# A change to a kernel

A Trainium2 kernel in raw Bass for eight cores. Each change is traced through the code before it is run; then its result is given, and at the end why.

## The inputs

From the reference program:

~~~python
D_MODEL = 1024
BATCH = 4
SEQ = 8192
DEPTH = 1
RET_HEADS = 4
RET_DK = 128
RET_DV = 256
RET_CHUNK = 128
SWA_HEADS = 8
SWA_KV_HEADS = 2
SWA_DH = 64
WINDOW = 128
D_FF = 4 * D_MODEL
EPS = 1e-6
RET_QK = RET_HEADS * RET_DK
RET_V = RET_HEADS * RET_DV
SWA_Q = SWA_HEADS * SWA_DH
SWA_KV = SWA_KV_HEADS * SWA_DH
IN_SPLITS = (RET_QK, RET_QK, RET_V, RET_V, SWA_Q, SWA_KV, SWA_KV, D_MODEL, D_MODEL)
D_IN = sum(IN_SPLITS)
SPLIT_IDX = tuple(int(i) for i in np.cumsum(IN_SPLITS)[:-1])
def setup_inputs(seed: int = 0) -> dict:
    key = jax.random.key(seed)
    ks = jax.random.split(key, 13)
    f32 = jnp.float32
    def dense(k, fan_in, fan_out):
        return jax.random.normal(k, (DEPTH, fan_in, fan_out), f32) * (fan_in ** -0.5)
    def gain(k):
        return 1.0 + 0.02 * jax.random.normal(k, (DEPTH, D_MODEL), f32)
    return {
        "x": jax.random.normal(ks[0], (BATCH, SEQ, D_MODEL), f32),
        "pre_mix_norm": gain(ks[1]),
        "w_in": dense(ks[2], D_MODEL, D_IN),
        "w_ret_out": dense(ks[3], RET_V, D_MODEL),
        "w_swa_out": dense(ks[4], SWA_Q, D_MODEL),
        "w_out": dense(ks[5], D_MODEL, D_MODEL),
        "sinks": 0.5 * jax.random.normal(ks[6], (DEPTH, SWA_HEADS), f32),
        "post_mix_norm": gain(ks[7]),
        "pre_mlp_norm": gain(ks[8]),
        "w_up": dense(ks[9], D_MODEL, D_FF),
        "w_down": dense(ks[10], D_FF, D_MODEL),
        "post_mlp_norm": gain(ks[11]),
    }
~~~

## The kernel

This version passes the check below. Parts that the changes do not touch are left out, as marked.

~~~python
import numpy as np
import ml_dtypes
import concourse.bass as bass
import concourse.mybir as mybir
from concourse.bass_utils import run_bass_kernel_spmd
F32 = mybir.dt.float32
BF16 = mybir.dt.bfloat16
ALU = mybir.AluOpType
AF = mybir.ActivationFunctionType
D = 1024
EPS = 1e-6
# ... lines 12 to 19 stand in the diff
    C = 128
    lg = np.log(1.0 - np.exp2(-5.0 - np.arange(H, dtype=np.float64)))
    i = np.arange(C, dtype=np.float64)
    dk = 128.0 ** -0.5
# ... lines 24 to 37 left out
    for g in range(2):
        for r in range(4):
            sl = slopes[g * 4 + r]
# ... lines 41 to 47 left out
    ident = np.eye(128, dtype=np.float32).astype(ml_dtypes.bfloat16)
    return dict(
# ... lines 50 to 54 left out
        c_ident=ident,
    ), cd
class Sb:
    def __init__(self, nc):
        self.nc = nc
        self.off = 16384 + 256
        self.n = 0
    def __call__(self, shape, dtype, name):
        nb = 4 if dtype == F32 else 2
        for s in shape[1:]:
            nb *= s
        t = self.nc.alloc_sbuf_tensor_at("%s_%d" % (name, self.n), list(shape), dtype, offset=self.off)
        self.n += 1
# ... lines 68 to 73 stand in the diff
    nc = bass.Bass("TRN2", target_bir_lowering=False)
    _, cd = _consts(True)
    Tn = NT * 128
    def din(name, shape, dt=F32):
        return nc.dram_tensor(name, list(shape), dt, kind="ExternalInput").ap()
    x_d = din("x", [Tn, D])
    xp_d = din("xprev", [NP * 128, D])
    w_in_d = din("w_in", [D, 5888])
    w_ro_d = din("w_ret_out", [1024, D])
    w_so_d = din("w_swa_out", [512, D])
    w_o_d = din("w_out", [D, D])
    w_up_d = din("w_up", [D, 4096])
    w_dn_d = din("w_down", [4096, D])
    g_pre_d = din("pre_mix_norm", [1, D])
    g_pm_d = din("post_mix_norm", [1, D])
    g_pl_d = din("pre_mlp_norm", [1, D])
    g_pml_d = din("post_mlp_norm", [1, D])
# ... lines 91 to 97 left out
    out_d = nc.dram_tensor("out", [Tn, D], F32, kind="ExternalOutput").ap()
    xT_d = nc.dram_tensor("xT_s", [NT, 128, 8 * 128], BF16, kind="Internal").ap()
    retT_d = nc.dram_tensor("retT_s", [NT, 128, 8 * 128], BF16, kind="Internal").ap()
    swaT_d = nc.dram_tensor("swaT_s", [NT, 128, 4 * 128], BF16, kind="Internal").ap()
    sem = nc.alloc_semaphore
    bank = [nc.alloc_psum_tensor("bank%d" % i, [128, 512], F32) for i in range(8)]
    bankh = [b[:].bitcast(BF16) for b in bank]
# ... lines 105 to 112 stand in the diff
    c_gq = sb([128, 512], F32, "c_gq")
    c_kd = sb([128, 512], F32, "c_kd")
    c_e = sb([128, 2048], F32, "c_e")
    c_e0 = sb([128, 1024], F32, "c_e0")
# ... lines 117 to 121 left out
    xin = sb.ring(4, [128, D], F32, "xin")
    xs = sb.ring(2, [128, D], BF16, "xs")
# ... lines 124 to 142 left out
    gst = sb.ring(2, [128, 4, 6], F32, "gnst")
    gmv = sb.ring(2, [128, 4, 2], F32, "gnmv")
    grs = sb.ring(2, [128, 4], F32, "gnrs")
    gnb = sb.ring(2, [128, 4], F32, "gnnb")
# ... lines 147 to 185 stand in the diff
    ld_xin = [sem("ld_xin%d" % i) for i in range(4)]
    po_init = sem("po_init")
    ac_sk8 = sem("ac_sk8")
    ve_sink = sem("ve_sink")
    ac_ss, ac_rs, ve_rc, ve_xs = sem("ac_ss"), sem("ac_rs"), sem("ve_rc"), sem("ve_xs")
    pe_tr, ac_xT = sem("pe_tr"), sem("ac_xT")
    pe_qr, pe_kr, pe_qs, pe_ksvs, pe_krt, pe_v, pe_g = [sem("pe_" + n) for n in ("qr", "kr", "qs", "ksvs", "krt", "v", "g")]
    ac_qr, ve_qd, ve_kr, ac_qs, ve_ks, ve_vs, ve_kd, ac_v, ve_v, ac_g = [
        sem(n) for n in ("ac_qr", "ve_qd", "ve_kr", "ac_qs", "ve_ks", "ve_vs", "ve_kd", "ac_v", "ve_v", "ac_g")]
    pe_rs, ve_pt, pe_ss, ac_es, po_p = sem("pe_rs"), sem("ve_pt"), sem("pe_ss"), sem("ac_es"), sem("po_p")
    pe_o, ve_bs, ve_ba, ac_gr, ve_g1, ve_g2, ac_on, ve_ret = [
        sem(n) for n in ("pe_o", "ve_bs", "ve_ba", "ac_gr", "ve_g1", "ve_g2", "ac_on", "ve_ret")]
    pe_kv, ve_S, ac_sb = sem("pe_kv"), sem("ve_S"), sem("ac_sb")
    pe_sw, ve_dn, ve_d2, ve_sw = sem("pe_sw"), sem("ve_dn"), sem("ve_d2"), sem("ve_sw")
    pe_rt, ve_rT = sem("pe_rt"), sem("ve_rT")
# ... lines 201 to 227 stand in the diff
        e.wait_ge(ac_on, 4 * NT)
        e.wait_ge(ve_rT, NT)
        e.wait_ge(ve_sw, NT)
        e.wait_ge(po_p, 4 * NT)
        for i in range(2):
            e.wait_ge(st_swaT[i], 16 * (NT // 2))
# ... lines 234 to 249 stand in the diff
                                   identity=ident[:])
            ins.then_inc(done, 1)
        def tr(i):
# ... lines 253 to 258 left out
        def tok(i, c0, n, b, off, done):
            for k in range(8):
                ins = pe.matmul(bank[b][:, off:off + n], lhsT=xT[i % 3][:, k, :], rhs=winA[:, k, c0:c0 + n],
                                start=(k == 0), stop=(k == 7))
            if done is not None:
                ins.then_inc(done, 1)
        def feat(i, c0, nt, b, done):
            for t in range(nt):
                for k in range(8):
                    ins = pe.matmul(bank[b][:, t * 128:(t + 1) * 128], lhsT=winA[:, k, c0 + t * 128:c0 + (t + 1) * 128],
                                    rhs=xT[i % 3][:, k, :], start=(k == 0), stop=(k == 7))
            if done is not None:
                ins.then_inc(done, 1)
# ... lines 272 to 322 left out
        def scores(c):
# ... lines 324 to 329 left out
            for h in range(4):
                ins = pe.matmul(bank[0][:, h * 128:(h + 1) * 128], lhsT=krT[c % 2][:, h, :], rhs=qrT[c % 2][:, h, :],
# ... lines 332 to 354 left out
        def o_gn(c):
# ... lines 356 to 361 left out
            for h in range(4):
# ... lines 363 to 371 left out
                ins = pe.matmul(dst, lhsT=qdT[c % 2][:, h, :], rhs=Sbf[c % 2][:, h * 256:(h + 1) * 256],
# ... lines 373 to 375 left out
        def kv(i):
# ... lines 377 to 379 left out
            for h in range(4):
# ... lines 381 to 392 left out
                ins = pe.matmul(bank[2 + h // 2][:, (h % 2) * 256:(h % 2 + 1) * 256],
# ... lines 394 to 397 left out
        def swaout(c):
# ... lines 399 to 408 left out
            for g in range(2):
# ... lines 410 to 412 left out
                for blk in range(2):
                    ins = pe.matmul(bank[5][g * 64:(g + 1) * 64, :], lhsT=ones64[:], rhs=pT[g * 2 + blk][:],
# ... lines 415 to 426 left out
        for i in range(NI):
# ... lines 428 to 438 left out
                if c >= 1:
                    ret_tr(c - 1)
            else:
# ... lines 442 to 448 stand in the diff
            act.wait_ge(ld_xin[i % 4], 16 * (i // 4 + 1))
            if i >= 2:
                act.wait_ge(pe_tr, i - 1)
            act.activation(out=xs[i % 2][:], in_=xin[i % 4][:], func=AF.Square,
                           accum_out=fss[i % 4][:, 0:1]).then_inc(ac_ss, 1)
            act.wait_ge(ac_ss, i + 1)
            act.activation(out=frs[i % 4][:, 0:1], in_=fss[i % 4][:, 0:1], func=AF.Sqrt, scale=1.0 / D,
                           bias=epst[:, 0:1]).then_inc(ac_rs, 1)
        def tr(i):
# ... lines 458 to 465 left out
            act.copy(out=xT[i % 3][:], in_=bankh[5][:, 0:1024].rearrange("p (k t) -> p k t", k=8)).then_inc(ac_xT, 1)
# ... lines 467 to 494 left out
        def o_gn(c):
            act.wait_ge(ve_ba, 4 * c + 4)
            act.activation(out=grs[c % 2][:], in_=gmv[c % 2][:, :, 1], func=AF.Sqrt,
                           bias=epst[:, 0:1]).then_inc(ac_gr, 1)
# ... lines 499 to 501 left out
            for h in range(4):
                act.activation(out=on[c % 2][:, h * 256:(h + 1) * 256],
                               in_=bank[h // 2][:, (h % 2) * 256:(h % 2 + 1) * 256], func=AF.Identity,
                               bias=gnb[c % 2][:, h:h + 1], scale=grs[c % 2][:, h:h + 1]).then_inc(ac_on, 1)
# ... lines 506 to 530 left out
    def dve_first(dve):
        dve.wait_ge(ac_sk8, 1)
        for g in range(2):
            for r in range(4):
                dve.tensor_copy(out=sinkc[g * 64:(g + 1) * 64, r * 128:(r + 1) * 128],
# ... lines 536 to 542 stand in the diff
            dve.wait_ge(ve_rc, i + 1)
            dve.scalar_tensor_tensor(out=xs[i % 2][:], in0=xin[i % 4][:], scalar=frs[i % 4][:, 1:2], in1=gpre[:],
                                     op0=ALU.mult, op1=ALU.mult).then_inc(ve_xs, 1)
        def proj(i):
            c = i - NP
            if c >= 0:
# ... lines 549 to 551 left out
                dve.tensor_tensor(out=qdT[c % 2][:].rearrange("p h t -> p (h t)"), in0=bank[5][:], in1=c_gq[:],
                                  op=ALU.mult).then_inc(ve_qd, 1)
# ... lines 554 to 576 left out
        def o_gn(c):
            st, mv, rsd, nb = gst[c % 2], gmv[c % 2], grs[c % 2], gnb[c % 2]
# ... lines 579 to 640 left out
                swaout(c)
                if c >= 1:
                    ret_tr(c - 1)
# ... lines 644 to 649 stand in the diff
                pool.dma_start(out=winA[:, k, c0:c1], in_=w_in_d[k * 128:(k + 1) * 128, c0:c1]).then_inc(s, 16)
        for k in range(8):
            for t4 in range(4):
                pool.dma_start(
                    out=winA[:, k, 3072 + t4 * 128:3072 + (t4 + 1) * 128].rearrange("p (g d) -> p g d", g=2, d=64),
                    in_=w_in_d[k * 128:(k + 1) * 128, 3072:3584].rearrange("p (g t d) -> p t g d", g=2, t=4, d=64)[:, t4]
                ).then_inc(ld_qs, 16)
        pool.memset(ones64[:], 1.0).then_inc(po_init, 1)
        pool.memset(S[:], 0.0).then_inc(po_init, 1)
        pool.memset(Sbf[0][:], 0.0).then_inc(po_init, 1)
        pool.wait_ge(ld_const, 16 * 7)
        for c in range(NT):
            for j in range(4):
# ... lines 663 to 670 left out
                pool.tensor_tensor(out=pT[j][:], in0=es[j % 2][:], in1=ec, op=ALU.mult).then_inc(po_p, 1)
    def sp_first(sp):
        for t_, d_ in ((c_dt, c_dt_d), (c_gq, c_gq_d), (c_kd, c_kd_d), (c_e, c_e_d), (c_e0, c_e0_d), (ident, c_id_d)):
            sp.dma_start(out=t_[:], in_=d_[:, :]).then_inc(ld_const, 16)
        sp.dma_start(out=gpre[:], in_=g_pre_d[0:1, :].partition_broadcast(128)).then_inc(ld_const, 16)
        sp.dma_start(out=sk8[:], in_=sinks_d[0:1, :].partition_broadcast(128)).then_inc(ld_sk8, 16)
        def load(i):
            src = xp_d[i * 128:(i + 1) * 128, :] if i < NP else x_d[(i - NP) * 128:(i - NP + 1) * 128, :]
            if i >= 4:
                sp.wait_ge(ve_xs, i - 3)
            sp.dma_start(out=xin[i % 4][:], in_=src).then_inc(ld_xin[i % 4], 16)
        def stores(i):
            c = i - NP
            if c >= 0:
                sp.wait_ge(ve_sw, c + 1)
                sp.dma_start(out=swaT_d[c], in_=swaT[c % 2][:]).then_inc(st_swaT[c % 2], 16)
                sp.wait_ge(ac_xT, i + 1)
                sp.dma_start(out=xT_d[c], in_=xT[i % 3][:].rearrange("p k t -> p (k t)")).then_inc(st_xT[c % 3], 16)
                if c >= 1:
                    sp.wait_ge(ve_rT, c)
                    sp.dma_start(out=retT_d[c - 1], in_=retT[(c - 1) % 2][:].rearrange("p k t -> p (k t)")
                                 ).then_inc(st_retT[(c - 1) % 2], 16)
        for i in range(3):
            load(i)
        for i in range(NI):
            if i >= 1:
                stores(i - 1)
            if i + 3 < NI:
                load(i + 3)
        stores(NI - 1)
        sp.wait_ge(ve_rT, NT)
        c = NT - 1
# ... lines 703 to 838 stand in the diff
            pool.dma_start(out=wso[g * 64:(g + 1) * 64, :, :],
# ... lines 840 to 895 stand in the diff
        for g in range(1, NG):
# ... lines 897 to 917 stand in the diff
                    pe.wait_ge(ld_wup[ft // 8], 16 * 8)
                if n >= 3:
                    pe.wait_ge(ac_rr, n - 2)
                for k in range(8):
                    ins = pe.matmul(bank[n % 3][:, 0:256], lhsT=wup[:, k, ft * 128:(ft + 1) * 128],
                                    rhs=cxT[g % 2][:, k, :], start=(k == 0), stop=(k == 7))
                ins.then_inc(pe_up, 1)
        def down(g):
# ... lines 926 to 1051 stand in the diff
            pe_first(pe)
            pe_second(pe)
            pe_third(pe)
        @block.scalar
# ... lines 1056 to 1117 left out
~~~

## The check

Each version is built for the chip and then run in the instruction-level simulator with its race detector on. The run must end, and the outputs must be finite and agree with the reference within bounds. A version can fail by a data race, a semaphore race, a deadlock, NaN or inf, wrong values, a read of memory that it has not written, or a refusal by the build. The simulator fills memory that was never written with NaN and refuses most reads of bytes that still belong to an earlier tile.

## Change 1, to the kernel above

~~~diff
--- before.py
+++ after.py
@@ -12,8 +12,7 @@
 NT = 32
 NP = 32
 NI = NT + NP
-NG = NT // 4
-NGC = NT // 2
+NG = NT // 2
 QR, KR, VR, GR, QS, KS, VS = 0, 512, 1024, 2048, 3072, 3584, 3712
 def _consts(first_half):
     H = 4
@@ -68,6 +67,11 @@
         self.off += (nb + 31) // 32 * 32
         assert self.off <= 229376, ("SBUF overflow", self.off)
         return t
+    def at(self, off, shape, dtype, name):
+        keep, self.off = self.off, off
+        t = self(shape, dtype, name)
+        self.off = keep
+        return t
     def ring(self, n, shape, dtype, name):
         return [self(shape, dtype, name) for _ in range(n)]
 def build():
@@ -105,8 +109,10 @@
     sb = Sb(nc)
     ident = sb([128, 128], BF16, "ident")
     epst = sb([128, 1], F32, "eps")
+    nhalf = sb([128, 1], F32, "nhalf")
     junk = sb([128, 1024], BF16, "junk")
     base = sb.off
+    top = 229376
     winA = sb([128, 8, 3840], BF16, "winA")
     gpre = sb([128, D], F32, "gpre")
     c_dt = sb([128, 512], F32, "c_dt")
@@ -147,39 +153,42 @@
     fss = sb.ring(4, [128, 4], F32, "fss")
     frs = sb.ring(4, [128, 4], F32, "frs")
     sb.off = base
+    wup = sb([128, 8, 4096], BF16, "wup")
+    wb = sb.off
     wro = sb([128, 8, 1024], BF16, "wro")
     wso = sb([128, 4, 1024], BF16, "wso")
     wg = sb([128, 8, 2048], BF16, "wg")
     wo = sb([128, 8, 1024], BF16, "wo")
-    gpm = sb([128, D], F32, "gpm")
-    xTg = sb.ring(2, [128, 8, 512], BF16, "xTg")
-    retTg = sb.ring(2, [128, 8, 512], BF16, "retTg")
-    swaTg = sb.ring(2, [128, 4, 512], BF16, "swaTg")
+    mT = sb.ring(2, [128, 8, 256], BF16, "mT")
+    bw = sb.off
+    gpl = sb.at(top - 8192, [128, D], F32, "gpl")
+    gpml = sb.at(top - 4096, [128, D], F32, "gpml")
+    sb.off = bw
+    xTg = sb.ring(2, [128, 2, 8, 128], BF16, "xTg")
+    retTg = sb.ring(2, [128, 2, 8, 128], BF16, "retTg")
+    swaTg = sb.ring(2, [128, 2, 4, 128], BF16, "swaTg")
     sgr = sb.ring(2, [128, 512], F32, "sgr")
     sgs = sb.ring(2, [128, 512], F32, "sgs")
     t1 = sb.ring(2, [128, 512], F32, "t1")
     t2 = sb.ring(2, [128, 512], F32, "t2")
-    mT = sb.ring(2, [128, 8, 512], BF16, "mT")
-    xres = sb.ring(3, [128, D], F32, "xres")
-    xo = sb.ring(2, [128, D], F32, "xo")
+    gpm = sb([128, D], F32, "gpm")
+    xres = sb.ring(2, [128, D], F32, "xres")
+    btmp = sb([128, 2, 512], F32, "btmp")
     bss = sb.ring(4, [128, 4], F32, "bss")
-    brs = sb.ring(4, [128, 4], F32, "brs")
-    sb.off = base
-    wup = sb([128, 8, 4096], BF16, "wup")
+    assert sb.off <= top - 8192
+    sb.off = wb
     wdn = sb([128, 32, 1024], BF16, "wdn")
-    gpl = sb([128, D], F32, "gpl")
-    gpml = sb([128, D], F32, "gpml")
-    cxin = sb.ring(2, [128, D], F32, "cxin")
+    uT = sb([128, 32, 256], BF16, "uT")
+    assert sb.off == bw
+    cx = sb.ring(5, [128, D], F32, "cx")
+    rr = sb.ring(2, [128, 256], F32, "rr")
     cxs = sb.ring(2, [128, D], BF16, "cxs")
     cxT = sb.ring(2, [128, 8, 256], BF16, "cxT")
-    rr = sb.ring(2, [128, 256], F32, "rr")
-    uT = sb([128, 32, 256], BF16, "uT")
-    cxres = sb.ring(2, [128, D], F32, "cxres")
-    cxo = sb.ring(2, [128, D], F32, "cxo")
+    cx += sb.ring(3, [128, D], F32, "cx")
+    ctmp = sb([128, 2, 512], F32, "ctmp")
     css = sb.ring(4, [128, 4], F32, "css")
-    crs = sb.ring(4, [128, 4], F32, "crs")
     dss = sb.ring(4, [128, 4], F32, "dss")
-    drs = sb.ring(4, [128, 4], F32, "drs")
+    assert sb.off <= top - 8192
     ld_const = sem("ld_const")
     ld_sk8 = sem("ld_sk8")
     ld_kr, ld_vr, ld_ksvs, ld_qr, ld_gr, ld_qs = [sem("ld_w_" + n) for n in ("kr", "vr", "ksvs", "qr", "gr", "qs")]
@@ -201,27 +210,25 @@
     st_swaT = [sem("st_swaT%d" % i) for i in range(2)]
     st_xT = [sem("st_xT%d" % i) for i in range(3)]
     st_retT = [sem("st_retT%d" % i) for i in range(2)]
-    ld_wro, ld_wso, ld_wg, ld_wo, ld_gpm = [sem("ld_" + n) for n in ("wro", "wso", "wg", "wo", "gpm")]
+    ld_wro, ld_wso, ld_wg, ld_wo, ld_gb = [sem("ld_" + n) for n in ("wro", "wso", "wg", "wo", "gb")]
     ld_bx = [sem("ld_bx%d" % i) for i in range(2)]
     ld_br = [sem("ld_br%d" % i) for i in range(2)]
     ld_bs = [sem("ld_bs%d" % i) for i in range(2)]
-    ld_xres = [sem("ld_xres%d" % i) for i in range(3)]
+    ld_xres = [sem("ld_xres%d" % i) for i in range(2)]
     st_x1 = [sem("st_x1_%d" % i) for i in range(2)]
     pe_yr, pe_ys, pe_gr, pe_gs, pe_z = sem("pe_yr"), sem("pe_ys"), sem("pe_gr"), sem("pe_gs"), sem("pe_z")
     ac_sgr, ac_sgs, ve_t1, ve_t2, po_m = sem("ac_sgr"), sem("ac_sgs"), sem("ve_t1"), sem("ve_t2"), sem("po_m")
-    ac_bs, ve_bsum, ac_brs, ve_brc, ve_xo, po_xo = [
-        sem(n) for n in ("ac_bs", "ve_bsum", "ac_brs", "ve_brc", "ve_xo", "po_xo")]
+    ac_bs, po_bsum, po_bms, po_brs, ve_btmp, ve_x1 = [
+        sem(n) for n in ("ac_bs", "po_bsum", "po_bms", "po_brs", "ve_btmp", "ve_x1")]
     ld_wup = [sem("ld_wup%d" % i) for i in range(4)]
-    ld_wdn = [sem("ld_wdn%d" % i) for i in range(4)]
-    ld_gc = sem("ld_gc")
-    ld_cx = [sem("ld_cx%d" % i) for i in range(2)]
-    ld_cr = [sem("ld_cr%d" % i) for i in range(2)]
-    st_out = [sem("st_out%d" % i) for i in range(2)]
-    ac_css, ac_crs, ve_crc, ve_cxs, pe_ctr, ac_cxT = [
-        sem(n) for n in ("ac_css", "ac_crs", "ve_crc", "ve_cxs", "pe_ctr", "ac_cxT")]
+    ld_wdn = [sem("ld_wdn%d" % i) for i in range(8)]
+    ld_cx = [sem("ld_cx%d" % i) for i in range(8)]
+    st_out = [sem("st_out%d" % i) for i in range(8)]
+    ac_css, po_cms, po_crs, ve_cxs, pe_ctr, ve_cxT = [
+        sem(n) for n in ("ac_css", "po_cms", "po_crs", "ve_cxs", "pe_ctr", "ve_cxT")]
     pe_up, ac_rr, po_u, pe_dn = sem("pe_up"), sem("ac_rr"), sem("po_u"), sem("pe_dn")
-    ac_ds, ve_dsum, ac_drs, ve_drc, ve_co, po_co = [
-        sem(n) for n in ("ac_ds", "ve_dsum", "ac_drs", "ve_drc", "ve_co", "po_co")]
+    ac_ds, po_dsum, po_dms, po_drs, ve_ctmp, ve_co = [
+        sem(n) for n in ("ac_ds", "po_dsum", "po_dms", "po_drs", "ve_ctmp", "ve_co")]
     def after_first(e):
         e.wait_ge(pe_rt, NT)
         e.wait_ge(ac_sb, NT + 1)
@@ -234,16 +241,9 @@
             e.wait_ge(st_retT[i], 16 * (NT // 2))
         for i in range(3):
             e.wait_ge(st_xT[i], 16 * len(range(i, NT, 3)))
-    def after_second(e):
-        e.wait_ge(pe_z, 2 * NT)
-        e.wait_ge(ac_brs, NT)
-        e.wait_ge(ve_xo, 2 * NT)
-        e.wait_ge(po_xo, NT)
-        for i in range(2):
-            e.wait_ge(st_x1[i], 16 * (NT // 2))
     def pe_first(pe):
         pe.wait_ge(ld_const, 16 * 7)
-        pe.wait_ge(po_init, 4)
+        pe.wait_ge(po_init, 5)
         def transposes(b, src, done):
             for k in range(8):
                 ins = pe.transpose(out=bankh[b][:, k * 128:(k + 1) * 128], in_=src[:, k * 128:(k + 1) * 128],
@@ -442,7 +442,7 @@
                 kv(i)
         ret_tr(NT - 1)
     def act_first(act):
-        act.wait_ge(po_init, 4)
+        act.wait_ge(po_init, 5)
         act.wait_ge(ld_sk8, 16)
         act.activation(out=sk8[:], in_=sk8[:], func=AF.Exp).then_inc(ac_sk8, 1)
         def norm(i):
@@ -536,7 +536,7 @@
                                 in_=sk8[g * 64:(g + 1) * 64, g * 4 + r:g * 4 + r + 1].to_broadcast([64, 128])
                                 ).then_inc(ve_sink, 1)
         dve.wait_ge(ld_const, 16 * 7)
-        dve.wait_ge(po_init, 4)
+        dve.wait_ge(po_init, 5)
         def norm(i):
             dve.wait_ge(ac_rs, i + 1)
             dve.reciprocal(out=frs[i % 4][:, 1:2], in_=frs[i % 4][:, 0:1]).then_inc(ve_rc, 1)
@@ -644,6 +644,7 @@
         ret_tr(NT - 1)
     def pool_first(pool):
         pool.memset(epst[:], EPS).then_inc(po_init, 1)
+        pool.memset(nhalf[:], -0.5).then_inc(po_init, 1)
         for (s, c0, c1) in ((ld_kr, 512, 1024), (ld_vr, 1024, 2048), (ld_ksvs, 3584, 3840), (ld_qr, 0, 512),
                             (ld_gr, 2048, 3072)):
             for k in range(8):
@@ -703,136 +704,132 @@
         sp.dma_start(out=retT_d[c], in_=retT[c % 2][:].rearrange("p k t -> p (k t)")).then_inc(st_retT[c % 2], 16)
     def pe_second(pe):
         after_first(pe)
-        pe.wait_ge(ld_wro, 16 * 8)
-        pe.wait_ge(ld_wso, 16 * 2)
-        pe.wait_ge(ld_wg, 16 * 16)
-        def merge(g, dt):
-            n = 8 * g + dt
-            b = 4 * (dt % 2)
+        def fill(b, w, c0, kk, src, done):
+            for t in range(2):
+                for k in range(kk):
+                    ins = pe.matmul(bank[b][:, t * 256:(t + 1) * 256].rearrange("p (c t) -> p c t", c=2),
+                                    lhsT=w[:, k, c0 + t * 128:c0 + (t + 1) * 128], rhs=src[:, :, k, :],
+                                    start=(k == 0), stop=(k == kk - 1))
+            ins.then_inc(done, 1)
+        def merge(g, j):
+            n = 4 * g + j
             r = g % 2
-            dsl = slice(dt * 128, (dt + 1) * 128)
-            dsl2 = slice(1024 + dt * 128, 1024 + (dt + 1) * 128)
-            if dt in (2, 3) and g >= 1:
-                pe.wait_ge(ve_xo, 2 * (4 * (g - 1) + 2 * (dt % 2)) + 4)
-            if dt >= 2 or g >= 1:
-                pe.wait_ge(ve_t2, n - 1)
-                pe.wait_ge(ac_sgs, n - 1)
-            if dt == 0:
-                pe.wait_ge(ld_br[r], 16 * 4 * (g // 2 + 1))
-            for k in range(8):
-                ins = pe.matmul(bank[b][:], lhsT=wro[:, k, dsl], rhs=retTg[r][:, k, :], start=(k == 0), stop=(k == 7))
-            ins.then_inc(pe_yr, 1)
-            if dt == 0:
-                pe.wait_ge(ld_bs[r], 16 * 4 * (g // 2 + 1))
-            for k in range(4):
-                ins = pe.matmul(bank[b + 1][:], lhsT=wso[:, k, dsl], rhs=swaTg[r][:, k, :], start=(k == 0), stop=(k == 3))
-            ins.then_inc(pe_ys, 1)
-            if dt == 0:
-                pe.wait_ge(ld_bx[r], 16 * 4 * (g // 2 + 1))
-            for k in range(8):
-                ins = pe.matmul(bank[b + 2][:], lhsT=wg[:, k, dsl], rhs=xTg[r][:, k, :], start=(k == 0), stop=(k == 7))
-            ins.then_inc(pe_gr, 1)
-            for k in range(8):
-                ins = pe.matmul(bank[b + 3][:], lhsT=wg[:, k, dsl2], rhs=xTg[r][:, k, :], start=(k == 0), stop=(k == 7))
-            ins.then_inc(pe_gs, 1)
+            if n == 0:
+                pe.wait_ge(ld_wg, 16 * 16)
+            if j == 0:
+                pe.wait_ge(ld_bx[r], 32 * (g // 2 + 1))
+            if n >= 1:
+                pe.wait_ge(ac_sgr, n)
+            fill(0, wg, j * 256, 8, xTg[r], pe_gr)
+            if n >= 1:
+                pe.wait_ge(ac_sgs, n)
+            fill(1, wg, 1024 + j * 256, 8, xTg[r], pe_gs)
+            if n == 0:
+                pe.wait_ge(ld_wro, 16 * 8)
+                pe.wait_ge(ld_wso, 16 * 2)
+            if j == 0:
+                pe.wait_ge(ld_br[r], 32 * (g // 2 + 1))
+                pe.wait_ge(ld_bs[r], 32 * (g // 2 + 1))
+            if n >= 1:
+                pe.wait_ge(ve_t1, n)
+            fill(2, wro, j * 256, 8, retTg[r], pe_yr)
+            if n >= 1:
+                pe.wait_ge(ve_t2, n)
+            fill(3, wso, j * 256, 4, swaTg[r], pe_ys)
         def out(g):
-            for cc in range(4):
-                if g + 1 < NG:
-                    n = 8 * (g + 1) + cc // 2
-                    pe.wait_ge(ve_t2, n + 1)
-                    pe.wait_ge(ac_sgs, n + 1)
-                else:
-                    pe.wait_ge(ve_t2, 8 * NG)
-                    pe.wait_ge(ac_sgs, 8 * NG)
+            if g == 0:
+                pe.wait_ge(ld_wo, 16 * 8)
+            for cc in range(2):
+                if g >= 1:
+                    pe.wait_ge(ve_btmp, 2 * (2 * (g - 1) + cc) + 2)
                 for ct in range(2):
-                    for half in range(2):
-                        pe.wait_ge(po_m, 8 * g + half * 4 + 4)
-                        for dt in range(half * 4, half * 4 + 4):
-                            ins = pe.matmul(bank[2 * cc + ct][:], lhsT=mT[g % 2][:, dt, cc * 128:(cc + 1) * 128],
+                    for j in range(4):
+                        pe.wait_ge(po_m, 4 * g + j + 1)
+                        for dt in range(2 * j, 2 * j + 2):
+                            ins = pe.matmul(bank[4 + 2 * cc + ct][:], lhsT=mT[g % 2][:, dt, cc * 128:(cc + 1) * 128],
                                             rhs=wo[:, dt, ct * 512:(ct + 1) * 512], start=(dt == 0), stop=(dt == 7))
                     ins.then_inc(pe_z, 1)
         for g in range(NG):
             merge(g, 0)
-            merge(g, 1)
             if g >= 1:
-                if g == 1:
-                    pe.wait_ge(ld_wo, 16 * 8)
                 out(g - 1)
-            for dt in range(2, 8):
-                merge(g, dt)
+            for j in range(1, 4):
+                merge(g, j)
         out(NG - 1)
-    def post_act(act, c, b0, b1, ssr, rsr, full, sqs, sumd, rsd):
-        ss, rs = ssr[c % 4], rsr[c % 4]
-        for hf, b in ((0, b0), (1, b1)):
-            act.wait_ge(full, 2 * c + hf + 1)
-            act.activation(out=junk[:, hf * 512:(hf + 1) * 512], in_=bank[b][:], func=AF.Square,
-                           accum_out=ss[:, hf:hf + 1]).then_inc(sqs, 1)
-        act.wait_ge(sumd, c + 1)
-        act.activation(out=rs[:, 0:1], in_=ss[:, 2:3], func=AF.Sqrt, scale=1.0 / D, bias=epst[:, 0:1]).then_inc(rsd, 1)
-    def post_dve(dve, c, b0, b1, ssr, rsr, gam, xot, sqs, sumd, rsd, rcd, xod):
-        ss, rs = ssr[c % 4], rsr[c % 4]
-        dve.wait_ge(sqs, 2 * c + 2)
-        dve.tensor_tensor(out=ss[:, 2:3], in0=ss[:, 0:1], in1=ss[:, 1:2], op=ALU.add).then_inc(sumd, 1)
-        dve.wait_ge(rsd, c + 1)
-        dve.reciprocal(out=rs[:, 1:2], in_=rs[:, 0:1]).then_inc(rcd, 1)
-        dve.wait_ge(rcd, c + 1)
-        for hf, b in ((0, b0), (1, b1)):
-            dve.scalar_tensor_tensor(out=xot[:, hf * 512:(hf + 1) * 512], in0=bank[b][:], scalar=rs[:, 1:2],
-                                     in1=gam[:, hf * 512:(hf + 1) * 512], op0=ALU.mult, op1=ALU.mult).then_inc(xod, 1)
     def act_second(act):
         after_first(act)
-        def merge(g, dt):
-            n = 8 * g + dt
-            b = 4 * (dt % 2)
+        def merge(g, j):
+            n = 4 * g + j
             act.wait_ge(pe_gr, n + 1)
             if n >= 2:
                 act.wait_ge(ve_t1, n - 1)
-            act.activation(out=sgr[dt % 2][:], in_=bank[b + 2][:], func=AF.Sigmoid).then_inc(ac_sgr, 1)
+            act.activation(out=sgr[n % 2][:], in_=bank[0][:], func=AF.Sigmoid).then_inc(ac_sgr, 1)
             act.wait_ge(pe_gs, n + 1)
             if n >= 2:
                 act.wait_ge(ve_t2, n - 1)
-            act.activation(out=sgs[dt % 2][:], in_=bank[b + 3][:], func=AF.Sigmoid).then_inc(ac_sgs, 1)
+            act.activation(out=sgs[n % 2][:], in_=bank[1][:], func=AF.Sigmoid).then_inc(ac_sgs, 1)
         def out(g):
-            for cc in range(4):
-                post_act(act, 4 * g + cc, 2 * cc, 2 * cc + 1, bss, brs, pe_z, ac_bs, ve_bsum, ac_brs)
+            for cc in range(2):
+                c = 2 * g + cc
+                if c >= 4:
+                    act.wait_ge(po_bsum, c - 3)
+                for hf in range(2):
+                    act.wait_ge(pe_z, 2 * c + hf + 1)
+                    act.activation(out=junk[:, hf * 512:(hf + 1) * 512], in_=bank[4 + 2 * cc + hf][:], func=AF.Square,
+                                   accum_out=bss[c % 4][:, hf:hf + 1]).then_inc(ac_bs, 1)
         for g in range(NG):
             merge(g, 0)
-            merge(g, 1)
             if g >= 1:
                 out(g - 1)
-            for dt in range(2, 8):
-                merge(g, dt)
+            for j in range(1, 4):
+                merge(g, j)
         out(NG - 1)
     def dve_second(dve):
         after_first(dve)
-        dve.wait_ge(ld_gpm, 16)
-        def merge(g, dt):
-            n = 8 * g + dt
-            b = 4 * (dt % 2)
+        dve.wait_ge(ld_gb, 48)
+        def merge(g, j):
+            n = 4 * g + j
             if n >= 2:
                 dve.wait_ge(po_m, n - 1)
             dve.wait_ge(pe_yr, n + 1)
             dve.wait_ge(ac_sgr, n + 1)
-            dve.tensor_tensor(out=t1[dt % 2][:], in0=bank[b][:], in1=sgr[dt % 2][:], op=ALU.mult).then_inc(ve_t1, 1)
+            dve.tensor_tensor(out=t1[n % 2][:], in0=bank[2][:], in1=sgr[n % 2][:], op=ALU.mult).then_inc(ve_t1, 1)
             dve.wait_ge(pe_ys, n + 1)
             dve.wait_ge(ac_sgs, n + 1)
-            dve.tensor_tensor(out=t2[dt % 2][:], in0=bank[b + 1][:], in1=sgs[dt % 2][:], op=ALU.mult).then_inc(ve_t2, 1)
-        def out(g):
-            for cc in range(4):
-                c = 4 * g + cc
-                if c >= 2:
-                    dve.wait_ge(st_x1[c % 2], 16 * (c // 2))
-                post_dve(dve, c, 2 * cc, 2 * cc + 1, bss, brs, gpm, xo[c % 2], ac_bs, ve_bsum, ac_brs, ve_brc, ve_xo)
+            dve.tensor_tensor(out=t2[n % 2][:], in0=bank[3][:], in1=sgs[n % 2][:], op=ALU.mult).then_inc(ve_t2, 1)
+        def post(c):
+            b = 4 + 2 * (c % 2)
+            dve.wait_ge(po_brs, c + 1)
+            dve.wait_ge(ld_xres[c % 2], 16 * (c // 2 + 1))
+            if c >= 1:
+                dve.wait_ge(ve_x1, 2 * c)
+            for hf in range(2):
+                dve.scalar_tensor_tensor(out=btmp[:, hf, :], in0=bank[b + hf][:], scalar=bss[c % 4][:, 3:4],
+                                         in1=gpm[:, hf * 512:(hf + 1) * 512], op0=ALU.mult, op1=ALU.mult
+                                         ).then_inc(ve_btmp, 1)
+            for hf in range(2):
+                sl = slice(hf * 512, (hf + 1) * 512)
+                dve.wait_ge(ve_btmp, 2 * c + hf + 1)
+                dve.tensor_tensor(out=xres[c % 2][:, sl], in0=xres[c % 2][:, sl], in1=btmp[:, hf, :],
+                                  op=ALU.add).then_inc(ve_x1, 1)
         for g in range(NG):
             merge(g, 0)
+            if g >= 1:
+                post(2 * g - 2)
             merge(g, 1)
             if g >= 1:
-                out(g - 1)
-            for dt in range(2, 8):
-                merge(g, dt)
-        out(NG - 1)
+                post(2 * g - 1)
+            merge(g, 2)
+            merge(g, 3)
+        post(NT - 2)
+        post(NT - 1)
     def pool_second(pool):
         after_first(pool)
+        for k in range(8):
+            for hf in range(2):
+                pool.dma_start(out=wg[:, k, hf * 1024:(hf + 1) * 1024],
+                               in_=w_in_d[k * 128:(k + 1) * 128, 3840 + hf * 1024:3840 + (hf + 1) * 1024]
+                               ).then_inc(ld_wg, 16)
         for k in range(8):
             pool.dma_start(out=wro[:, k, :], in_=w_ro_d[k * 128:(k + 1) * 128, :]).then_inc(ld_wro, 16)
         for g in range(2):
@@ -840,56 +837,72 @@
                            in_=w_so_d[g * 256:(g + 1) * 256, :].rearrange("(r d) c -> d r c", r=4, d=64)
                            ).then_inc(ld_wso, 16)
         for k in range(8):
-            for hf in range(2):
-                pool.dma_start(out=wg[:, k, hf * 1024:(hf + 1) * 1024],
-                               in_=w_in_d[k * 128:(k + 1) * 128, 3840 + hf * 1024:3840 + (hf + 1) * 1024]
-                               ).then_inc(ld_wg, 16)
-        for k in range(8):
             pool.dma_start(out=wo[:, k, :], in_=w_o_d[k * 128:(k + 1) * 128, :]).then_inc(ld_wo, 16)
-        def merge(g, dt):
-            n = 8 * g + dt
-            if g >= 2 and dt == 0:
-                pool.wait_ge(pe_z, 8 * (g - 1))
+        for q in range(4):
+            for k in range(8):
+                pool.dma_start(out=wup[:, k, q * 1024:(q + 1) * 1024],
+                               in_=w_up_d[k * 128:(k + 1) * 128, q * 1024:(q + 1) * 1024]).then_inc(ld_wup[q], 16)
+        def merge(g, j):
+            n = 4 * g + j
+            if g >= 2 and j == 0:
+                pool.wait_ge(pe_z, 4 * (g - 1))
             pool.wait_ge(ve_t1, n + 1)
             pool.wait_ge(ve_t2, n + 1)
-            pool.tensor_tensor(out=mT[g % 2][:, dt, :], in0=t1[dt % 2][:], in1=t2[dt % 2][:],
-                               op=ALU.add).then_inc(po_m, 1)
-        def out(g):
-            for cc in range(4):
-                c = 4 * g + cc
-                pool.wait_ge(ve_xo, 2 * c + 2)
-                pool.wait_ge(ld_xres[c % 3], 16 * (c // 3 + 1))
-                pool.tensor_tensor(out=xo[c % 2][:], in0=xo[c % 2][:], in1=xres[c % 3][:], op=ALU.add).then_inc(po_xo, 1)
+            pool.tensor_tensor(out=mT[g % 2][:, 2 * j:2 * j + 2, :].rearrange("p k t -> p (k t)"), in0=t1[n % 2][:],
+                               in1=t2[n % 2][:], op=ALU.add).then_inc(po_m, 1)
+        def inv_root(c):
+            ss = bss[c % 4]
+            pool.wait_ge(ac_bs, 2 * c + 2)
+            if c >= 4:
+                pool.wait_ge(ve_btmp, 2 * (c - 4) + 2)
+            pool.tensor_tensor(out=ss[:, 2:3], in0=ss[:, 0:1], in1=ss[:, 1:2], op=ALU.add).then_inc(po_bsum, 1)
+            pool.wait_ge(po_bsum, c + 1)
+            pool.tensor_scalar(out=ss[:, 2:3], in0=ss[:, 2:3], scalar1=1.0 / D, scalar2=EPS, op0=ALU.mult,
+                               op1=ALU.add).then_inc(po_bms, 1)
+            pool.wait_ge(po_bms, c + 1)
+            pool.tensor_tensor(out=ss[:, 3:4], in0=ss[:, 2:3], in1=nhalf[:], op=ALU.pow).then_inc(po_brs, 1)
         for g in range(NG):
             merge(g, 0)
-            merge(g, 1)
             if g >= 1:
-                out(g - 1)
-            for dt in range(2, 8):
-                merge(g, dt)
-        out(NG - 1)
+                inv_root(2 * g - 2)
+                inv_root(2 * g - 1)
+            for j in range(1, 4):
+                merge(g, j)
+        pool.wait_ge(pe_ys, 4 * NG)
+        for j in range(7):
+            pool.dma_start(out=wdn[:, j * 4:(j + 1) * 4, :],
+                           in_=w_dn_d[j * 512:(j + 1) * 512, :].rearrange("(j p) c -> p j c", p=128)
+                           ).then_inc(ld_wdn[j], 16)
+        inv_root(NT - 2)
+        inv_root(NT - 1)
+        pool.wait_ge(pe_z, 2 * NT)
+        pool.dma_start(out=wdn[:, 28:32, :], in_=w_dn_d[3584:4096, :].rearrange("(j p) c -> p j c", p=128)
+                       ).then_inc(ld_wdn[7], 16)
     def sp_second(sp):
         after_first(sp)
-        sp.dma_start(out=gpm[:], in_=g_pm_d[0:1, :].partition_broadcast(128)).then_inc(ld_gpm, 16)
         def loads(g):
             if g >= 2:
-                sp.wait_ge(pe_gs, 8 * (g - 1))
+                sp.wait_ge(pe_ys, 4 * (g - 1))
             for s, tl, src, kk in ((ld_bx, xTg, xT_d, 8), (ld_br, retTg, retT_d, 8), (ld_bs, swaTg, swaT_d, 4)):
-                for cc in range(4):
-                    sp.dma_start(out=tl[g % 2][:, :, cc * 128:(cc + 1) * 128],
-                                 in_=src[4 * g + cc].rearrange("p (k t) -> p k t", k=kk)).then_inc(s[g % 2], 16)
+                for cc in range(2):
+                    sp.dma_start(out=tl[g % 2][:, cc, :, :],
+                                 in_=src[2 * g + cc].rearrange("p (k t) -> p k t", k=kk)).then_inc(s[g % 2], 16)
         def xres_load(c):
-            if c >= 3:
-                sp.wait_ge(po_xo, c - 2)
-            sp.dma_start(out=xres[c % 3][:], in_=x_d[c * 128:(c + 1) * 128, :]).then_inc(ld_xres[c % 3], 16)
+            if c >= 2:
+                sp.wait_ge(st_x1[c % 2], 16 * (c // 2))
+            sp.dma_start(out=xres[c % 2][:], in_=x_d[c * 128:(c + 1) * 128, :]).then_inc(ld_xres[c % 2], 16)
         def out(g):
-            for cc in range(4):
-                c = 4 * g + cc
-                sp.wait_ge(po_xo, c + 1)
-                sp.dma_start(out=out_d[c * 128:(c + 1) * 128, :], in_=xo[c % 2][:]).then_inc(st_x1[c % 2], 16)
+            for cc in range(2):
+                c = 2 * g + cc
+                sp.wait_ge(ve_x1, 2 * c + 2)
+                sp.dma_start(out=out_d[c * 128:(c + 1) * 128, :], in_=xres[c % 2][:]).then_inc(st_x1[c % 2], 16)
+            for cc in range(2):
+                c = 2 * g + cc
                 if c + 2 < NT:
                     xres_load(c + 2)
         loads(0)
+        for t_, d_ in ((gpm, g_pm_d), (gpl, g_pl_d), (gpml, g_pml_d)):
+            sp.dma_start(out=t_[:], in_=d_[0:1, :].partition_broadcast(128)).then_inc(ld_gb, 16)
         loads(1)
         xres_load(0)
         xres_load(1)
@@ -897,21 +910,25 @@
             out(g - 1)
             if g + 1 < NG:
                 loads(g + 1)
+        sp.wait_ge(pe_ys, 4 * NG)
+        for c in range(4):
+            if c < 2:
+                sp.wait_ge(st_x1[c], 16 * (NT // 2 - 1))
+            sp.dma_start(out=cx[c][:], in_=out_d[c * 128:(c + 1) * 128, :]).then_inc(ld_cx[c], 16)
         out(NG - 1)
     def pe_third(pe):
-        after_second(pe)
-        def prep(g):
-            for cc in range(2):
-                c = 2 * g + cc
-                pe.wait_ge(ve_cxs, c + 1)
-                if c >= 1:
-                    pe.wait_ge(ac_cxT, c)
-                for k in range(8):
-                    ins = pe.transpose(out=bankh[3][:, k * 128:(k + 1) * 128], in_=cxs[c % 2][:, k * 128:(k + 1) * 128],
-                                       identity=ident[:])
-                ins.then_inc(pe_ctr, 1)
+        pe.wait_ge(ac_sgs, 4 * NG)
+        pe.wait_ge(ve_t2, 4 * NG)
+        def prep(c):
+            pe.wait_ge(ve_cxs, c + 1)
+            if c >= 1:
+                pe.wait_ge(ve_cxT, c)
+            for k in range(8):
+                ins = pe.transpose(out=bankh[3][:, k * 128:(k + 1) * 128], in_=cxs[c % 2][:, k * 128:(k + 1) * 128],
+                                   identity=ident[:])
+            ins.then_inc(pe_ctr, 1)
         def up(g, f0, f1):
-            pe.wait_ge(ac_cxT, 2 * g + 2)
+            pe.wait_ge(ve_cxT, 2 * g + 2)
             for ft in range(f0, f1):
                 n = 32 * g + ft
                 if g == 0 and ft % 8 == 0:
@@ -926,126 +943,158 @@
             for cc in range(2):
                 c = 2 * g + cc
                 if c >= 2:
-                    pe.wait_ge(ve_co, 2 * (c - 1))
+                    pe.wait_ge(ve_ctmp, 2 * (c - 2) + 2)
+                else:
+                    pe.wait_ge(ve_btmp, 2 * NT)
                 for ct in range(2):
-                    for q in range(4):
-                        if g == 0:
-                            pe.wait_ge(ld_wdn[q], 16 * 2)
-                        pe.wait_ge(po_u, 32 * g + 8 * q + 8)
-                        for ff in range(8 * q, 8 * q + 8):
+                    for q in range(8):
+                        if c == 0 and ct == 0:
+                            pe.wait_ge(ld_wdn[q], 16)
+                        pe.wait_ge(po_u, 32 * g + 4 * q + 4)
+                        for ff in range(4 * q, 4 * q + 4):
                             ins = pe.matmul(bank[4 + 2 * cc + ct][:], lhsT=uT[:, ff, cc * 128:(cc + 1) * 128],
                                             rhs=wdn[:, ff, ct * 512:(ct + 1) * 512], start=(ff == 0), stop=(ff == 31))
                     ins.then_inc(pe_dn, 1)
         prep(0)
-        for g in range(NGC):
-            up(g, 0, 16)
-            if g + 1 < NGC:
-                prep(g + 1)
+        prep(1)
+        for g in range(NG):
+            up(g, 0, 10)
+            if g + 1 < NG:
+                prep(2 * g + 2)
+            up(g, 10, 16)
+            if g + 1 < NG:
+                prep(2 * g + 3)
             up(g, 16, 32)
             down(g)
     def act_third(act):
-        after_second(act)
-        def prep_in(g):
+        act.wait_ge(ve_t1, 4 * NG)
+        def squares(g):
             for cc in range(2):
                 c = 2 * g + cc
-                act.wait_ge(ld_cx[c % 2], 16 * (c // 2 + 1))
-                if c >= 2:
-                    act.wait_ge(pe_ctr, c - 1)
-                act.activation(out=cxs[c % 2][:], in_=cxin[c % 2][:], func=AF.Square,
+                act.wait_ge(ld_cx[c % 8], 16 * (c // 8 + 1))
+                if c >= 4:
+                    act.wait_ge(po_cms, c - 3)
+                act.activation(out=junk[:], in_=cx[c % 8][:], func=AF.Square,
                                accum_out=css[c % 4][:, 0:1]).then_inc(ac_css, 1)
-                act.wait_ge(ac_css, c + 1)
-                act.activation(out=crs[c % 4][:, 0:1], in_=css[c % 4][:, 0:1], func=AF.Sqrt, scale=1.0 / D,
-                               bias=epst[:, 0:1]).then_inc(ac_crs, 1)
-                act.wait_ge(pe_ctr, c + 1)
-                if g >= 2:
-                    act.wait_ge(pe_up, 32 * (g - 1))
-                act.copy(out=cxT[g % 2][:, :, cc * 128:(cc + 1) * 128],
-                         in_=bankh[3][:, 0:1024].rearrange("p (k t) -> p k t", k=8)).then_inc(ac_cxT, 1)
-        def up(g, f0, f1):
-            for ft in range(f0, f1):
+        def up(g):
+            for ft in range(32):
                 n = 32 * g + ft
                 act.wait_ge(pe_up, n + 1)
                 if n >= 2:
                     act.wait_ge(po_u, n - 1)
                 act.activation(out=rr[n % 2][:], in_=bank[n % 3][:, 0:256], func=AF.Relu).then_inc(ac_rr, 1)
-        prep_in(0)
-        for g in range(NGC):
-            up(g, 0, 16)
-            if g + 1 < NGC:
-                prep_in(g + 1)
-            up(g, 16, 32)
-            for cc in range(2):
-                post_act(act, 2 * g + cc, 4 + 2 * cc, 5 + 2 * cc, dss, drs, pe_dn, ac_ds, ve_dsum, ac_drs)
+        def post(c):
+            if c >= 4:
+                act.wait_ge(po_dsum, c - 3)
+            for hf in range(2):
+                act.wait_ge(pe_dn, 2 * c + hf + 1)
+                act.activation(out=junk[:, hf * 512:(hf + 1) * 512], in_=bank[4 + 2 * (c % 2) + hf][:], func=AF.Square,
+                               accum_out=dss[c % 4][:, hf:hf + 1]).then_inc(ac_ds, 1)
+        squares(0)
+        squares(1)
+        for g in range(NG):
+            up(g)
+            post(2 * g)
+            if g + 2 < NG:
+                squares(g + 2)
+            post(2 * g + 1)
     def dve_third(dve):
-        after_second(dve)
-        dve.wait_ge(ld_gc, 32)
-        def prep(g):
-            for cc in range(2):
-                c = 2 * g + cc
-                dve.wait_ge(ac_crs, c + 1)
-                dve.reciprocal(out=crs[c % 4][:, 1:2], in_=crs[c % 4][:, 0:1]).then_inc(ve_crc, 1)
-                dve.wait_ge(ve_crc, c + 1)
-                dve.scalar_tensor_tensor(out=cxs[c % 2][:], in0=cxin[c % 2][:], scalar=crs[c % 4][:, 1:2], in1=gpl[:],
-                                         op0=ALU.mult, op1=ALU.mult).then_inc(ve_cxs, 1)
+        dve.wait_ge(po_m, 4 * NG)
+        def prep(c):
+            dve.wait_ge(po_crs, c + 1)
+            if c >= 2:
+                dve.wait_ge(pe_ctr, c - 1)
+            dve.scalar_tensor_tensor(out=cxs[c % 2][:], in0=cx[c % 8][:], scalar=css[c % 4][:, 2:3], in1=gpl[:],
+                                     op0=ALU.mult, op1=ALU.mult).then_inc(ve_cxs, 1)
+        def prepT(c):
+            g, cc = divmod(c, 2)
+            dve.wait_ge(pe_ctr, c + 1)
+            if g >= 2:
+                dve.wait_ge(pe_up, 32 * (g - 1))
+            dve.tensor_copy(out=cxT[g % 2][:, :, cc * 128:(cc + 1) * 128],
+                            in_=bankh[3][:, 0:1024].rearrange("p (k t) -> p k t", k=8)).then_inc(ve_cxT, 1)
+        def post(c):
+            b = 4 + 2 * (c % 2)
+            dve.wait_ge(po_drs, c + 1)
+            if c >= 1:
+                dve.wait_ge(ve_co, 2 * c)
+            for hf in range(2):
+                dve.scalar_tensor_tensor(out=ctmp[:, hf, :], in0=bank[b + hf][:], scalar=dss[c % 4][:, 3:4],
+                                         in1=gpml[:, hf * 512:(hf + 1) * 512], op0=ALU.mult, op1=ALU.mult
+                                         ).then_inc(ve_ctmp, 1)
+            for hf in range(2):
+                sl = slice(hf * 512, (hf + 1) * 512)
+                dve.wait_ge(ve_ctmp, 2 * c + hf + 1)
+                dve.tensor_tensor(out=cx[c % 8][:, sl], in0=cx[c % 8][:, sl], in1=ctmp[:, hf, :],
+                                  op=ALU.add).then_inc(ve_co, 1)
         prep(0)
-        for g in range(NGC):
-            if g + 1 < NGC:
-                prep(g + 1)
-            for cc in range(2):
-                c = 2 * g + cc
-                if c >= 2:
-                    dve.wait_ge(st_out[c % 2], 16 * (c // 2))
-                post_dve(dve, c, 4 + 2 * cc, 5 + 2 * cc, dss, drs, gpml, cxo[c % 2], ac_ds, ve_dsum, ac_drs, ve_drc, ve_co)
+        prep(1)
+        prepT(0)
+        prepT(1)
+        dve.wait_ge(st_x1[0], 16 * (NT // 2))
+        dve.wait_ge(st_x1[1], 16 * (NT // 2))
+        for g in range(NG):
+            if g + 1 < NG:
+                prep(2 * g + 2)
+                prep(2 * g + 3)
+                prepT(2 * g + 2)
+                prepT(2 * g + 3)
+            post(2 * g)
+            post(2 * g + 1)
     def pool_third(pool):
-        after_second(pool)
-        for q in range(4):
-            for k in range(8):
-                pool.dma_start(out=wup[:, k, q * 1024:(q + 1) * 1024],
-                               in_=w_up_d[k * 128:(k + 1) * 128, q * 1024:(q + 1) * 1024]).then_inc(ld_wup[q], 16)
-        for j in range(8):
-            pool.dma_start(out=wdn[:, j * 4:(j + 1) * 4, :],
-                           in_=w_dn_d[j * 512:(j + 1) * 512, :].rearrange("(j p) c -> p j c", p=128)
-                           ).then_inc(ld_wdn[j // 2], 16)
-        for g in range(NGC):
+        def inv_root(c):
+            ss = css[c % 4]
+            pool.wait_ge(ac_css, c + 1)
+            if c >= 4:
+                pool.wait_ge(ve_cxs, c - 3)
+            pool.tensor_scalar(out=ss[:, 1:2], in0=ss[:, 0:1], scalar1=1.0 / D, scalar2=EPS, op0=ALU.mult,
+                               op1=ALU.add).then_inc(po_cms, 1)
+            pool.wait_ge(po_cms, c + 1)
+            pool.tensor_tensor(out=ss[:, 2:3], in0=ss[:, 1:2], in1=nhalf[:], op=ALU.pow).then_inc(po_crs, 1)
+        def inv_root_out(c):
+            ss = dss[c % 4]
+            pool.wait_ge(ac_ds, 2 * c + 2)
+            if c >= 4:
+                pool.wait_ge(ve_ctmp, 2 * (c - 4) + 2)
+            pool.tensor_tensor(out=ss[:, 2:3], in0=ss[:, 0:1], in1=ss[:, 1:2], op=ALU.add).then_inc(po_dsum, 1)
+            pool.wait_ge(po_dsum, c + 1)
+            pool.tensor_scalar(out=ss[:, 2:3], in0=ss[:, 2:3], scalar1=1.0 / D, scalar2=EPS, op0=ALU.mult,
+                               op1=ALU.add).then_inc(po_dms, 1)
+            pool.wait_ge(po_dms, c + 1)
+            pool.tensor_tensor(out=ss[:, 3:4], in0=ss[:, 2:3], in1=nhalf[:], op=ALU.pow).then_inc(po_drs, 1)
+        for c in range(4):
+            inv_root(c)
+        for g in range(NG):
             for ft in range(32):
                 n = 32 * g + ft
                 pool.wait_ge(ac_rr, n + 1)
                 if g >= 1 and ft == 0:
                     pool.wait_ge(pe_dn, 4 * g)
                 pool.tensor_tensor(out=uT[:, ft, :], in0=rr[n % 2][:], in1=rr[n % 2][:], op=ALU.mult).then_inc(po_u, 1)
+            inv_root_out(2 * g)
+            if g + 2 < NG:
+                inv_root(2 * g + 4)
+                inv_root(2 * g + 5)
+            inv_root_out(2 * g + 1)
+    def sp_third(sp):
+        def load(c):
+            if c >= 8:
+                sp.wait_ge(st_out[c % 8], 16 * (c // 8))
+            sp.dma_start(out=cx[c % 8][:], in_=out_d[c * 128:(c + 1) * 128, :]).then_inc(ld_cx[c % 8], 16)
+        for i in range(2):
+            sp.wait_ge(st_x1[i], 16 * (NT // 2))
+        load(4)
+        load(5)
+        for g in range(NG):
+            if g + 3 < NG:
+                load(2 * g + 6)
+                load(2 * g + 7)
             for cc in range(2):
                 c = 2 * g + cc
-                pool.wait_ge(ve_co, 2 * c + 2)
-                pool.wait_ge(ld_cr[c % 2], 16 * (c // 2 + 1))
-                pool.tensor_tensor(out=cxo[c % 2][:], in0=cxo[c % 2][:], in1=cxres[c % 2][:],
-                                   op=ALU.add).then_inc(po_co, 1)
-    def sp_third(sp):
-        after_second(sp)
-        sp.dma_start(out=gpl[:], in_=g_pl_d[0:1, :].partition_broadcast(128)).then_inc(ld_gc, 16)
-        sp.dma_start(out=gpml[:], in_=g_pml_d[0:1, :].partition_broadcast(128)).then_inc(ld_gc, 16)
-        def cx_load(c):
-            if c >= 2:
-                sp.wait_ge(ve_cxs, c - 1)
-            sp.dma_start(out=cxin[c % 2][:], in_=out_d[c * 128:(c + 1) * 128, :]).then_inc(ld_cx[c % 2], 16)
-        def cr_load(c):
-            if c >= 2:
-                sp.wait_ge(po_co, c - 1)
-            sp.dma_start(out=cxres[c % 2][:], in_=out_d[c * 128:(c + 1) * 128, :]).then_inc(ld_cr[c % 2], 16)
-        cx_load(0)
-        cx_load(1)
-        for g in range(NGC):
-            if g + 1 < NGC:
-                cx_load(2 * g + 2)
-                cx_load(2 * g + 3)
-            cr_load(2 * g)
-            cr_load(2 * g + 1)
-            for cc in range(2):
-                c = 2 * g + cc
-                sp.wait_ge(po_co, c + 1)
-                sp.wait_ge(ld_cx[c % 2], 16 * (c // 2 + 1))
-                sp.dma_start(out=out_d[c * 128:(c + 1) * 128, :], in_=cxo[c % 2][:]).then_inc(st_out[c % 2], 16)
-        for i in range(2):
-            sp.wait_ge(st_out[i], 16 * (NT // 2))
+                sp.wait_ge(ve_co, 2 * c + 2)
+                sp.dma_start(out=out_d[c * 128:(c + 1) * 128, :], in_=cx[c % 8][:]).then_inc(st_out[c % 8], 16)
+        for i in range(8):
+            sp.wait_ge(st_out[i], 16 * (NT // 8))
     with nc.Block() as block:
         @block.tensor
         def _(pe):
~~~

### Trace

1. The hunks, in order.
   - Constants: `NG` becomes 16 and `NGC` goes.
   - `Sb.at` places a tile at a fixed offset.
   - `nhalf` is added, `top = 229376`.
   - The second and third phases' SBUF is laid out again: `wup` lies below both; `wdn`/`uT` lie over `wro`..`mT`; `cx`, `rr`, `cxs`, `cxT`, `ctmp`, `css`, `dss` lie over `xTg`..`btmp`; `gpl`/`gpml` sit at the top.
   - Semaphores are renamed and added; `after_second` is removed.
   - `po_init` waits go from 4 to 5.
   - Second phase: banks 0-3 for merges, 4-7 for the output, inverse root on Pool.
   - Third phase: banks 0-2 up, 3 transposes, 4-7 down, `cx` ring of 8, with separate hand-over waits per engine.

2. Space. `base` is 16640 + 256 + 32 + 32 + 2048 = 19008. `wup` takes 65536, so `wb` = 84544. `wro` 16384, `wso` 8192, `wg` 32768, `wo` 16384 and `mT` 2 × 4096 give `bw` = 166464. `wdn` 65536 + `uT` 16384 from `wb` is also 166464, so `assert sb.off == bw` holds. From `bw`, the second phase is:
   - `xTg` to 174656, `retTg` to 182848, `swaTg` to 186944
   - `sgr` to 191040, `sgs` to 195136, `t1` to 199232, `t2` to 203328
   - `gpm` to 207424, `xres` to 215616, `btmp` to 219712, `bss` to 219840

   That is below `top - 8192` = 221184. The third phase is:
   - `cx[0..4]` to 186944, `rr` to 188992, `cxs` to 193088, `cxT` to 201280
   - `cx[5..7]` to 213568, `ctmp` to 217664, `css` to 217792, `dss` to 217920

   All asserts hold. The overlay pairs are followed below.

3. `po_init`: the increments are `epst`, `nhalf`, `ones64`, `S`, `Sbf[0]`, five in all, and the three printed waits ask for 5. Pool reads `nhalf` only after `after_first`, whose `pe_rt` comes after PE's wait on 5. Closed.

4. Merge arithmetic. `fill` writes `bank[b][:, t*256:(t+1)*256]` viewed [128,2,128] from `src[:, :, k, :]`, also [128,2,128]. Group t=0 ends before t=1 starts. The Trainium skill's PSUM page says `first_mm` clears bits over the bank, not data, so t=0's finished sums stay. The 512 columns are (t, token), which matches `mT[g % 2][:, 2 * j:2 * j + 2, :]` flattened. Bank 0 at n=1 waits `ac_sgr` 1, and bank 3 waits `ve_t2` 1. At n=63 the waits ask for 63. Closed.

5. Second-phase output. Group g, cc uses banks 4+2cc and 5+2cc. For g=1, cc=0, PE waits `ve_btmp` 2, which is post(0) with both halves read; for g=15, cc=1 it waits 60, which is post(29). ACT's square of the same bank precedes through `ac_bs`, `po_bsum`, `po_brs`. The slots of `bss` at c=4 wait `po_bsum` 1 on ACT and `ve_btmp` 2 on Pool. `mT` at g=2 waits `pe_z` 4. In the loop PE, ACT, Pool and DVE all take merge(g,0) before group g-1's output, so no cycle appears. Closed.

6. SP, second phase. `loads(2)` waits `pe_ys` 4, and `xres_load(2)` waits `st_x1[0]` 16. After the loop SP waits `pe_ys` 64 and loads `cx[0..3]`, bytes 166464 to 182848, over `xTg` and `retTg`, whose last reader was PE. The rows 0..3 of `out_d` were stored: `st_x1` of 240 on each covers c up to 29. Closed.

7. `wdn`. Pieces 0..6 cover 84544 to 141888, exactly `wro`, `wso`, `wg`, and follow `pool.wait_ge(pe_ys, 4 * NG)`. Piece 7 covers 141888 to 150080, inside `wo`, and follows `pe_z` 64. `uT` (the end of `wo` and `mT`) is written by Pool after that same wait. Closed.

8. `rr`, `cxs`, `cxT`. `rr` lies on `sgr[0]`, whose reader is DVE; ACT waits `ve_t1` 64. `cxs` lies on `sgr[1]` and `sgs[0]`, read by DVE, which is also the writer; `ve_t2` 64 stands behind `po_m` 64. `cxT` lies on `sgs[1]`, `t1`, `t2[0]`; DVE waits `po_m` 64. Closed.

9. `cx[4..7]` and `ctmp`. `sp_third` waits 256 on both `st_x1` before `load(4)`, so `swaTg`, `t2[1]`, `gpm` and `xres` are finished with. `ctmp` lies on `xres[1]` and the first 2048 bytes of `btmp`; DVE waits both `st_x1` at 256 before post(0). Closed.

10. `css` and `dss`: bytes 217664 to 217920 lie inside `btmp`, 215616 to 219712. The offset is 2048, so `css[0]` is `btmp[:, 1, 0:4]`, and `css[0..3]` all lie within `btmp[:, 1, 0:32]`. Is the last use of `btmp` ordered before the first write of `css`?
    - DVE uses `btmp` in post(30) and post(31): `out=btmp[:, hf, :]`, then `in1=btmp[:, hf, :]`. post(30) needs `po_brs` 31, which needs `ac_bs` 62; post(31) needs `po_brs` 32, which needs `ac_bs` 64.
    - ACT ends `act_second` with the squares of c=30 and 31, taking `ac_bs` to 64. It then runs `act.wait_ge(ve_t1, 4 * NG)`, already met, and `squares(0)`.
    - `squares(0)` at c=0 waits only `ld_cx[0]` 16; the `po_cms` wait starts at c=4. It writes `accum_out=css[c % 4][:, 0:1]`.
    - `ld_cx[0]` comes from SP's early load, which waits `pe_ys` 64 and `st_x1[0]` 240. The latter covers stores to c=28 only.

    So no wait carries `ve_btmp` 64 or `ve_x1` 64 to ACT. PE's output for c=30 and 31 waited only for `ve_btmp` 58 and 60.

11. The other direction is also open. DVE's post(31) waits `po_brs` 32, an effect of ACT's 64th square, not of the square into `css[0]` issued after it. Hence the write of `css[0]` column 0 and DVE's write and read of `btmp[:, 1, 0]` have no order either way. ACT's queue order does not help, since the other party is DVE. Since post(31) cannot start before ACT's 64th square, it overlaps or follows ACT's move into the third phase whenever `cx[0]` has already arrived. The load was issued after the last merge, so that is likely.

12. Pool repeats the fault. After `inv_root(31)` and the `pe_z` wait, `pool_third` runs `inv_root(0)` on `css[0]`, waiting only `ac_css` 1. It writes columns 1 and 2, which are `btmp[:, 1, 1]` and `[:, 1, 2]`, with nothing waiting for post(31). If DVE's write lands later, the sum of squares is replaced; if ACT's lands between write and read, rows of c=31 are wrong. `dss` is first written after `pe_dn`, which waits `ve_btmp` 64. It also needs `po_u`, hence `ve_cxT` after DVE's post(31), so `dss` closes.

13. Remaining places, briefly. PE in phase three waits `ac_sgs` and `ve_t2` 64 for banks 0-3, and `ve_btmp` 64 before banks 4-7. `cx` slot reuse at c=8 waits `st_out[0]` 16. `cxs` waits `pe_ctr`; `uT` waits `pe_dn`. `junk` is rewritten by successive ACT squares with no direct wait, on one queue that the Trainium skill calls strict FIFO; nothing reads it, but the order of some of these writes rests on that queue alone, and that stays a doubt. `ALU.pow` as a two-tensor op on GpSimd: the Trainium skill does not say, and that stays a small doubt about the build.

14. Weighing. The fault found is the overlay of `css` on the second half of `btmp`: ACT's first third-phase square, then Pool's inverse root, against DVE's post(30) and post(31), unordered by any printed wait. Wrong values could follow from it, but the missing order is present on every schedule, so a race detector should report it first. The forecast is a data race in SBUF at the hand-over from the second phase to the third.

Verdict before the run: it fails with a data race (chance of passing: 5 in 100).

### Result

The version was refused by the build.

~~~text
AssertionError: SBUF tensor gpml_90_133 [225280, 229376) overlaps the runtime-reserved last 8 bytes [229368, 229376) of each SBUF partition; it must end at or below offset 229368
  line 1157, in kernel: nc = build()
  line 165, in build: gpml = sb.at(top - 4096, [128, D], F32, "gpml")
  line 72, in at: t = self(shape, dtype, name)
  line 65, in __call__: t = self.nc.alloc_sbuf_tensor_at("%s_%d" % (name, self.n), list(shape), dtype, offset=self.off)
~~~

## Why change 1 failed

Another version passed the same check. Against the failing version (the hunks that bear on the fault; 5 others are left out):

~~~diff
--- before.py
+++ after.py
@@ -111,8 +111,11 @@
     epst = sb([128, 1], F32, "eps")
     nhalf = sb([128, 1], F32, "nhalf")
     junk = sb([128, 1024], BF16, "junk")
+    bss = sb.ring(4, [128, 4], F32, "bss")
+    css = sb.ring(4, [128, 4], F32, "css")
+    dss = sb.ring(4, [128, 4], F32, "dss")
     base = sb.off
-    top = 229376
+    top = 229344
     winA = sb([128, 8, 3840], BF16, "winA")
     gpre = sb([128, D], F32, "gpre")
     c_dt = sb([128, 512], F32, "c_dt")
~~~

`top = 229376` and `gpml = sb.at(top - 4096, [128, D], F32, "gpml")` place a [128, 1024] fp32 tile, 4096 bytes per partition, at 225280 to 229376. The message gives the deciding rule: the last 8 bytes of each SBUF partition, 229368 to 229376, are reserved by the runtime, and a tensor must end at or below 229368. The tile runs 8 bytes over. `Sb` would not catch it, because its own `assert self.off <= 229376` admits exactly 229376; `alloc_sbuf_tensor_at`, which is called before that assert, refuses. `gpl`, ending at 225280, is clear. The earlier kernel had no tile pinned to the upper end: its rings grow upward from `base`.

The repair's `top = 229344` moves `gpml` to 225248 to 229344, 24 bytes below the bound, and `gpl` to 221152. That cures the refusal.

The room below `top - 8192` is still enough. The three four-slot rings placed ahead of `base` add 384 bytes. With their old lines gone, the second phase ends at 19392 + 65536 + 81920 + 53248 = 220096 and the third phase's tiles known from change 1 end at 84928 + 81920 + 51200 = 218048, both under 221152.

The ring lines in the printed hunk do not bear on the refusal, because the place of `gpml` depends on `top` alone. This build never reached any question of ordering.

On a chip. The build refuses this version, so no program exists and nothing reaches a chip.

The trace in hindsight. Step 2 went wrong. It summed the rising rings to 219840 and 217920, compared them with `top - 8192`, and closed with "All asserts hold". It never summed the two tiles above that line: 229376 - 4096 + 4096 = 229376, the very end of the partition. It was assumed that the limit in `Sb` is the allocator's limit. The arithmetic was on the page, but the 8-byte reservation is neither in the printed code nor on a skill page; the SBUF page gives 224 KiB active per partition, which is 229376. A tile ending with no slack deserved doubt.

Step 14 and the verdict were wrong in turn: they forecast a data race, but a refusal by the build comes before any race can be reported. The one doubt about the build, `ALU.pow` in step 13, is not what the message reports.

Steps 10 to 12, on `css` over `btmp`, are sound reading, though not run in this version. The passing version places `css` below `base`, so it lacks that overlay.

Step 13 left `junk` on queue order plus no reader. In the earlier kernel each chunk's squares into `junk` stood behind the previous chunk's `act.wait_ge(sumd, c + 1)`, and the change drops that wait, so between the two chunks of a group the order of those writes rests on queue order alone, which this run did not test.

To carry over. When a change pins a tile to the top of an SBUF partition, add its offset and size and compare the end with 229368, the allocator's bound in this message, not with the 229376 that the kernel's own assert allows.
